# A change to a kernel

A Trainium2 kernel in Tile for eight cores. Each change is traced through the code before it is run; then its result is given, and at the end why.

## The inputs

From the reference program:

~~~python
D_MODEL = 1024
BATCH = 1
SEQ = 1024
DEPTH = 2
N_MIXERS = 2
EXPAND = 2
D_INNER = EXPAND * D_MODEL
CONF_KERNEL = 31
HEADDIM = 64
SSD_HEADS = D_INNER // HEADDIM
SSD_GROUPS = 4
D_STATE = 128
SSD_CONV = 5
CHUNK = 128
SSD_CONV_DIM = D_INNER + 2 * SSD_GROUPS * D_STATE
SSD_IN = D_INNER + SSD_CONV_DIM + 2 * SSD_HEADS
N_CONF_LAYERS = (DEPTH + 1) // 2
N_SSD_LAYERS = DEPTH // 2
EPS = 1e-5
kernel_name = "bidir_conformer_ssd_hybrid"
_drawn_inputs = setup_float32
def setup_float32(seed: int = 0) -> dict:
    key = jax.random.key(0)
    ks = jax.random.split(key, 20)
    f32 = jnp.float32
    NC, NS = N_CONF_LAYERS, N_SSD_LAYERS
    x = jax.random.normal(ks[0], (BATCH, SEQ, D_MODEL), f32)
    norm_w = 1.0 + 0.02 * jax.random.normal(ks[1], (DEPTH, D_MODEL), f32)
    final_norm_w = 1.0 + 0.02 * jax.random.normal(ks[2], (D_MODEL,), f32)
    cm_w_in = jax.random.normal(ks[3], (NC, D_MODEL, 3 * D_INNER), f32) * D_MODEL ** -0.5
    cm_dw_w = jax.random.normal(ks[4], (NC, CONF_KERNEL, D_INNER), f32) * CONF_KERNEL ** -0.5
    cm_dw_b = 0.02 * jax.random.normal(ks[5], (NC, D_INNER), f32)
    cm_ln_w = 1.0 + 0.02 * jax.random.normal(ks[6], (NC, D_INNER), f32)
    cm_ln_b = 0.02 * jax.random.normal(ks[7], (NC, D_INNER), f32)
    cm_w_out = jax.random.normal(ks[8], (NC, D_INNER, D_MODEL), f32) * D_INNER ** -0.5
    ssd_w_in = jax.random.normal(ks[9], (NS, D_MODEL, SSD_IN), f32) * D_MODEL ** -0.5
    ssd_conv_w = jax.random.normal(ks[10], (NS, SSD_CONV, SSD_CONV_DIM), f32) * SSD_CONV ** -0.5
    ssd_conv_b = 0.02 * jax.random.normal(ks[11], (NS, SSD_CONV_DIM), f32)
    u = jax.random.uniform(ks[12], (NS, 2, SSD_HEADS), f32)
    dt0 = jnp.exp(u * (math.log(0.1) - math.log(0.001)) + math.log(0.001))
    ssd_dt_bias = dt0 + jnp.log(-jnp.expm1(-dt0))
    ssd_A_log = jnp.log(jax.random.uniform(ks[13], (NS, 2, SSD_HEADS), f32, 1.0, 16.0))
    ssd_D = 1.0 + 0.1 * jax.random.normal(ks[14], (NS, SSD_HEADS), f32)
    ssd_norm_w = 1.0 + 0.02 * jax.random.normal(ks[15], (NS, D_INNER), f32)
    ssd_w_out = jax.random.normal(ks[16], (NS, D_INNER, D_MODEL), f32) * D_INNER ** -0.5
    return {"x": x, "norm_w": norm_w, "final_norm_w": final_norm_w,
            "cm_w_in": cm_w_in, "cm_dw_w": cm_dw_w, "cm_dw_b": cm_dw_b,
            "cm_ln_w": cm_ln_w, "cm_ln_b": cm_ln_b, "cm_w_out": cm_w_out,
            "ssd_w_in": ssd_w_in, "ssd_conv_w": ssd_conv_w, "ssd_conv_b": ssd_conv_b,
            "ssd_dt_bias": ssd_dt_bias, "ssd_A_log": ssd_A_log, "ssd_D": ssd_D,
            "ssd_norm_w": ssd_norm_w, "ssd_w_out": ssd_w_out}
def setup_float32(seed=0):
    import zlib
    import numpy as np
    out = dict(_drawn_inputs(seed))
    spreads = {}
    factors = {'final_norm_w': 2.783,
     'cm_dw_b': 3.303,
     'cm_ln_w': 5.369,
     'cm_ln_b': 6.457,
     'ssd_conv_b': 2.683,
     'ssd_norm_w': 3.952}
    for name, (base, spread) in spreads.items():
        noise = np.random.default_rng([zlib.crc32(name.encode()), seed]).standard_normal(out[name].shape)
        drawn = base * np.exp(spread * noise) if base else spread * noise
        out[name] = __import__('jax').numpy.asarray(drawn.astype(out[name].dtype))
    for name, factor in factors.items():
        out[name] = (out[name] * factor).astype(out[name].dtype)
    return out
def setup_inputs():
    return {k: jnp.asarray(v).astype(jnp.bfloat16) for k, v in setup_float32(0).items()}
~~~

## The kernel

This version passes the check below. Parts that the changes do not touch are left out, as marked.

~~~python
from contextlib import ExitStack
import concourse.bass as bass
from concourse import mybir
from concourse.replica_groups import PhysicalAddress, get_dma_mask_from_physical, logical_to_physical_core_id
BF = mybir.dt.bfloat16
F32 = mybir.dt.float32
ACT = mybir.ActivationFunctionType
ALU = mybir.AluOpType
ENG = mybir.EngineType
G = [list(range(8))]
EPS = 1e-5
def input_shard_spec():
    return {}
def kernel(tc, ins, outs):
    nc = tc.nc
    x = ins["x"][0]
    out = outs[0][0]
    sdma = nc.sync.dma_start
    gdma = nc.gpsimd.dma_start
    with (
        tc.sbuf_pool(name="const", bufs=1) as cp,
        tc.sbuf_pool(name="big", bufs=1) as bp,
        tc.sbuf_pool(name="work", bufs=2) as wp,
        tc.psum_pool(name="psum", bufs=1) as pp,
        tc.tile_pool(name="dram", bufs=1, space=bass.MemoryType.DRAM) as dp,
        ExitStack() as order,
    ):
        def k4(name, shape):
            return bp.tile(shape, BF, name=name, tag="k4", bufs=7)
        def k2(name, shape):
            return bp.tile(shape, BF, name=name, tag="k2", bufs=10)
        def k8(name, shape):
            return bp.tile(shape, BF, name=name, tag="k8", bufs=4)
        def ps_mm(name="mm"):
            return pp.tile([128, 512], F32, name=name, tag="mm", bufs=4)
        def ps_acc(name="acc"):
            return pp.tile([128, 512], F32, name=name, tag="acc", bufs=2)
        def ps_tp(name="tp"):
            return pp.tile([128, 1024], BF, name=name, tag="tp", bufs=2)
# ... lines 40 to 42 left out
        vecn = cp.tile([16, 128], BF, name="vecn")
# ... lines 44 to 57 left out
        wo1 = bp.tile([128, 16, 1024], BF, name="wo1", tag="k32", bufs=1)
        wo1src = ins["cm_w_out"][0].rearrange("(k p) n -> p k n", p=128)
        def wo1_load(n):
            sdma(out=wo1[:, :, n * 256:(n + 1) * 256], in_=wo1src[:, :, n * 256:(n + 1) * 256])
        wo1_load(0)
        dww = cp.tile([32, 256], BF, name="dww")
        nc.vector.memset(dww[:], 0.0)
        sdma(out=dww[0:31, :], in_=ins["cm_dw_w"][0][:, bass.ds(pid * 256, 256)])
        vec = cp.tile([38, 128], BF, name="vec")
# ... lines 67 to 77 left out
        rowb = cp.tile([128, 5, 4], BF, name="rowb")
# ... lines 79 to 81 left out
        warm = cp.tile([128, 512], BF, name="warm")
        nc.vector.memset(warm[:], 0.5)
        tdum = cp.tile([128, 1], F32, name="tdum")
        nc.scalar.activation(out=tdum[:], in_=warm[:, 0:1], func=ACT.Tanh)
        def keep_warm(n):
            ps = pp.tile([128, 512], F32, name="wps", tag="mm", bufs=4)
            for _ in range(n):
                nc.tensor.matmul(ps[:], lhsT=warm[:, 0:128], rhs=warm[:], start=True, stop=True)
        keep_warm(5)
        onesf = cp.tile([128, 128], F32, name="onesf")
        nc.gpsimd.memset(onesf[:], 1.0)
        identf = cp.tile([128, 128], F32, name="identf")
        nc.gpsimd.affine_select(out=identf[:], in_=onesf[:], compare_op=ALU.is_equal, fill=0.0, base=0,
                                pattern=[[-1, 128]], channel_multiplier=1)
        ident = cp.tile([128, 128], BF, name="ident")
        nc.vector.tensor_copy(out=ident[:], in_=identf[:])
        mhalf = cp.tile([128, 8], F32, name="mhalf")
        nc.gpsimd.memset(mhalf[:], -0.5)
        onemean = cp.tile([128, 1], BF, name="onemean")
        nc.vector.memset(onemean[:], 1.0 / 2048)
        onesb = cp.tile([128, 128], BF, name="onesb")
        nc.vector.memset(onesb[:], 1.0)
        hid = cp.tile([128, 32], BF, name="hid")
# ... lines 105 to 108 left out
        ss = cp.tile([128, 8], F32, name="ss")
        rs = cp.tile([128, 8], F32, name="rs")
        dgx = k2("dgx", [128, 8, 128])
        hnT = [k8(f"hnT{h}", [128, 8, 512]) for h in range(2)]
        def sq_act(t):
            nc.scalar.activation(out=junk[:], in_=xt[t // 2][:, t % 2, :], func=ACT.Square, accum_out=ss[:, t:t + 1])
        def sq_dve(t):
            v = xt[t // 2][:, t % 2, :]
            nc.vector.scalar_tensor_tensor(out=h1[:], in0=v, scalar=1.0, in1=v, op0=ALU.mult, op1=ALU.mult, accum_out=ss[:, t:t + 1])
        def fin_x(i):
            sl = slice(4 * i, 4 * i + 4)
            nc.vector.tensor_scalar(out=rs[:, sl], in0=ss[:, sl], scalar1=1.0 / 1024, scalar2=EPS, op0=ALU.mult, op1=ALU.add)
            nc.gpsimd.tensor_tensor(out=rs[:, sl], in0=rs[:, sl], in1=mhalf[:, 0:4], op=ALU.pow)
        def dg_x(t):
            nc.vector.tensor_scalar(out=dgx[:, t, :], in0=ident[:], scalar1=rs[:, t:t + 1], scalar2=None, op0=ALU.mult)
        junk = wp.tile([128, 1024], BF, name="junk", tag="junk", bufs=1)
        h1 = bp.tile([128, 1024], F32, name="h1")
        def xpose(half, lo, hi):
            for k in range(lo, hi):
                ps = ps_mm("tx")
                for t in range(4):
                    i = 4 * half + t
                    nc.tensor.matmul(ps[:, t * 128:(t + 1) * 128], lhsT=xt[i // 2][:, i % 2, k * 128:(k + 1) * 128],
                                     rhs=dgx[:, i, :], start=True, stop=True)
                if k % 2 == 0:
                    nc.vector.tensor_scalar(out=hnT[half][:, k, :], in0=ps[:], scalar1=vn[:, k:k + 1], scalar2=None, op0=ALU.mult)
                else:
                    nc.scalar.activation(out=hnT[half][:, k, :], in_=ps[:], func=ACT.Copy, scale=vn[:, k:k + 1])
        def proj(w, cb, half):
            ps = ps_mm()
            for k in range(8):
                nc.tensor.matmul(ps[:], lhsT=w[:, k, cb * 128:(cb + 1) * 128], rhs=hnT[half][:, k, :], start=(k == 0), stop=(k == 7))
            return ps
# ... lines 142 to 147 left out
        def glu(cb, half):
            pv = proj(wv[0], cb, half)
            pg = proj(wv[1], cb, half)
            th = wp.tile([128, 512], BF, name="th", tag="th")
            nc.scalar.activation(out=th[:], in_=pg[:], func=ACT.Tanh, scale=0.5)
            nc.vector.scalar_tensor_tensor(out=upad[cb][:, 15 + half * 512:15 + half * 512 + 512], in0=th[:], scalar=1.0,
                                           in1=pv[:], op0=ALU.add, op1=ALU.mult)
        def xpose_raw(t):
            pr = [pp.tile([128, w, 128], BF, name=f"tr{j}", tag=tag, bufs=b) for j, (tag, w, b) in enumerate((("mm", 5, 4), ("tp", 3, 2) if t < 2 else ("acc", 3, 2)))]
            for k in range(8):
                nc.tensor.transpose(pr[k // 5][:, k % 5, :], xt[t // 2][:, t % 2, k * 128:(k + 1) * 128], ident[:])
            return pr
        def evac_raw(t, pr):
            sl = slice(128 * t, 128 * t + 128)
            nc.vector.tensor_tensor(out=hnT[0][:, 0:5, sl], in0=pr[0][:], in1=vn[:, 0:5].unsqueeze(2).broadcast_to([128, 5, 128]), op=ALU.mult)
            for k in range(5, 8):
                nc.scalar.activation(out=hnT[0][:, k, sl], in_=pr[1][:, k - 5, :], func=ACT.Copy, scale=vn[:, k:k + 1])
        vps = pp.tile([128, 512], BF, name="vps0", tag="mm", bufs=4)
        nc.tensor.transpose(vps[:, 0:16], vecn[:], ident[0:16, 0:16])
        vn = cp.tile([128, 16], F32, name="vn")
# ... lines 168 to 185 left out
        def projg(cb):
            for k in range(8):
                nc.tensor.matmul(pg0[cb][:], lhsT=wv[1][:, k, cb * 128:(cb + 1) * 128], rhs=hnT[0][:, k, :], start=(k == 0), stop=(k == 7))
        projg(0)
        prb = pp.tile([128, 512], F32, name="prb", tag="tp", bufs=2)
# ... lines 191 to 193 left out
        rsb0 = wp.tile([128, 512], BF, name="rsb0", tag="yt", bufs=8)
# ... lines 195 to 200 left out
        def z00(lo, hi):
            for k in range(lo, hi):
                nc.tensor.matmul(pz0[:], lhsT=wv[2][:, k, 0:128], rhs=hnT[0][:, k, :], start=(k == 0), stop=(k == 7))
        def zscale(cb, pz):
            zt = zts[cb] = wp.tile([128, 512], BF, name="zt", tag="yt", bufs=8)
            nc.vector.tensor_tensor(out=zt[:], in0=pz[:], in1=rsb0[:], op=ALU.mult)
        def zsilu0(cb, src, half):
            nc.scalar.activation(out=zs[cb][:, half * 4:half * 4 + 4, :], in_=src[:].rearrange("p (s t) -> p s t", s=4), func=ACT.Silu)
        v0 = []
        def val0(cb):
            v = wp.tile([128, 512], BF, name="v0", tag="yt", bufs=8)
            nc.vector.tensor_tensor(out=v[:], in0=pv0[cb][:], in1=rsb0[:], op=ALU.mult)
            v0.append(v)
# ... lines 214 to 219 left out
        def gate0(cb):
            g = wp.tile([128, 512], BF, name="g0", tag="sg")
            nc.vector.tensor_tensor(out=g[:], in0=pg0[cb][:], in1=rsb0[:], op=ALU.mult)
            th = wp.tile([128, 512], BF, name="th", tag="th")
            nc.scalar.activation(out=th[:], in_=g[:], func=ACT.Tanh, scale=0.5)
            g0.append(th)
        def u0(cb):
            nc.vector.scalar_tensor_tensor(out=upad[cb][:, 15:527], in0=g0[cb][:], scalar=1.0, in1=v0[cb][:], op0=ALU.add, op1=ALU.mult)
# ... lines 228 to 234 left out
        vc = cp.tile([128, 38], F32, name="vc")
# ... lines 236 to 238 left out
        dwT = cp.tile([128, 2, 32], BF, name="dwT")
# ... lines 240 to 244 left out
        trile = cp.tile([128, 128], F32, name="trile")
        nc.gpsimd.affine_select(out=trile[:], in_=onesf[:], compare_op=ALU.is_ge, fill=0.0, base=0,
                                pattern=[[1, 128]], channel_multiplier=-1)
        trige = cp.tile([128, 128], F32, name="trige")
        nc.gpsimd.affine_select(out=trige[:], in_=onesf[:], compare_op=ALU.is_ge, fill=0.0, base=0,
                                pattern=[[-1, 128]], channel_multiplier=1)
        mask2 = cp.tile([128, 2, 128], BF, name="mask2")
        nc.gpsimd.tensor_copy(out=mask2[:, 0, :], in_=trile[:])
        nc.gpsimd.tensor_copy(out=mask2[:, 1, :], in_=trige[:])
        lsel = cp.tile([128, 2, 128], BF, name="lsel")
        nc.gpsimd.tensor_scalar(out=lsel[:], in0=mask2[:], scalar1=-1.0, scalar2=1.0, op0=ALU.mult, op1=ALU.add)
        snw = vc[:, 16:18]
        hb = cp.tile([128, 3], F32, name="hb")
        nc.vector.tensor_scalar(out=hb[:, 0:2], in0=vc[:, 36:38], scalar1=0.5, scalar2=None, op0=ALU.mult)
        nc.vector.tensor_scalar(out=hb[:, 2:3], in0=vc[:, 20:21], scalar1=0.5, scalar2=None, op0=ALU.mult)
        dwst = cp.tile([128, 2, 4, 8], BF, name="dwst")
# ... lines 261 to 264 left out
        wd = bp.tile([128, 2, 32, 32], BF, name="wd", tag="k5", bufs=1)
# ... lines 266 to 271 left out
        uds = [[dp.tile([128, w], BF, name=f"ud{cb}{i}") for i, w in enumerate((527, 529))] for cb in range(2)]
        def bounce(cb, part):
            sdma(out=uds[cb][part][:], in_=upad[cb][:, 527 * part:527 + 529 * part])
        def spread(cb, part, eng=nc.sync):
            for q in range(4):
                e = 527 - 8 * q
                dst, src = (usts[cb][32 * q:32 * q + 32, :, 0:e], uds[cb][0][:, 8 * q:527]) if part == 0 else (
                    usts[cb][32 * q:32 * q + 32, :, e:1032], uds[cb][1][:, 0:1032 - e])
                eng.dma_start(out=dst, in_=src.rearrange("(g c) t -> c g t", c=32))
        win2 = ins["ssd_w_in"][0].rearrange("(k p) n -> p k n", p=128)
        wzd = bp.tile([128, 8, 264], BF, name="wzd")
        for d in range(2):
            sdma(out=wzd[:, :, 256 + 4 * d:260 + 4 * d], in_=win2[:, :, bass.ds(pid * 4 + (5120 + 32 * d), 4)])
        xown = bp.tile([128, 1024], BF, name="xown")
        sdma(out=xown[:], in_=x[bass.ds(pid * 128, 128), :])
        wbc = bp.tile([128, 8, 128], BF, name="wbc")
        wx = bp.tile([128, 8, 256], BF, name="wx")
# ... lines 289 to 308 left out
        rowf = cp.tile([128, 20], F32, name="rowf")
        nc.vector.tensor_copy(out=rowf[:], in_=rowb[:].rearrange("p a b -> p (a b)"))
        arow = cp.tile([128, 8], F32, name="arow")
# ... lines 312 to 319 left out
        def conv31(cb):
            for half in range(2):
                ps = ps_acc("cv")
                for i in range(8):
                    for cg in range(4):
                        nc.tensor.matmul(ps[32 * cg:32 * cg + 32, :], lhsT=wd[:, cb, cg * 8 + i, :],
                                         rhs=usts[cb][:, cg, half * 512 + i:half * 512 + i + 512],
                                         start=(i == 0), stop=(i == 7), tile_position=(0, 32 * cg))
                nc.scalar.activation(out=us[cb][:, half * 4:half * 4 + 4, :], in_=ps[:].rearrange("p (s t) -> p s t", s=4),
                                     func=ACT.Identity, bias=vc[:, 18 + cb:19 + cb])
# ... lines 330 to 333 left out
        def z1(half, lo, hi):
            for k in range(lo, hi):
                nc.tensor.matmul((pz10, pz11)[half][:], lhsT=wv[2][:, k, 128:256], rhs=hnT[half][:, k, :], start=(k == 0), stop=(k == 7))
# ... lines 337 to 340 left out
        stl = cp.tile([128, 8, 4], F32, name="stl")
        str_ = cp.tile([128, 8, 4], F32, name="str_")
        epsr = cp.tile([128, 8, 4], F32, name="epsr")
        nc.vector.memset(epsr[:], 0.0)
        nc.vector.memset(epsr[:].rearrange("p s (c k) -> p (s c) k", k=2)[:, :, 1:2], EPS / 16)
        mrc = cp.tile([128, 128], BF, name="mrc")
# ... lines 347 to 365 left out
        with tc.collective(replica_groups=G, shared_outs=[t[:] for t in zr + ur] + [str_[:]], sems=5) as cc:
            parts = [(zr[0], zs[0]), (ur[0], us[0]), (ur[1], us[1]), (str_, stl), (zr[1], zs[1])]
            def send(i):
                r, m = parts[i]
                return cc.remote_dma_broadcast_einops(r[:], m[:], remote_sem=cc.sems[i], rearrange="R p S t -> S p R t")
            incs = [send(i) for i in range(4)]
            cc.wait_inc(cc.sems[3], incs[3], acquire=[str_[:]])
            lst = cp.tile([128, 4], F32, name="lst")
# ... lines 374 to 377 left out
            dgl = cp.tile([128, 128], BF, name="dgl")
# ... lines 379 to 382 left out
            rstd = cp.tile([128, 128], BF, name="rstd")
# ... lines 384 to 386 left out
            mrow = cp.tile([128, 128], BF, name="mrow")
# ... lines 388 to 395 left out
        dg = bp.tile([128, 3, 5, 128], BF, name="dg", tag="k5", bufs=1)
# ... lines 397 to 401 left out
        def ln_y(cb, q):
            yt = yts[cb, q] = wp.tile([128, 4, 128], BF, name="yt", tag="yt", bufs=8)
            nc.vector.tensor_tensor(out=yt[:], in0=ur[cb][:, 4 * q:4 * q + 4, :], in1=rstd[:].unsqueeze(1).broadcast_to([128, 4, 128]), op=ALU.mult)
        def ln_mm(cb, q):
            sl = slice(4 * q, 4 * q + 4)
            ps = ps_mm("ln")
            for j in range(4):
                s = 2 * (4 * q + j) + cb
                reg = ps[:, j * 128:(j + 1) * 128]
                nc.tensor.matmul(reg, lhsT=dgw[:, s, :], rhs=yts[cb, q][:, j, :], start=True, stop=False)
                nc.tensor.matmul(reg, lhsT=lnr[:, s * 128:(s + 1) * 128], rhs=mrow[:], start=False, stop=True)
            sg = wp.tile([128, 4, 128], BF, name="sg", tag="sg")
            nc.scalar.activation(out=sg[:], in_=ps[:].rearrange("p (a b) -> p a b", a=4), func=ACT.Silu)
            nc.vector.tensor_tensor(out=gT[:, cb, sl, :], in0=sg[:], in1=zr[cb][:, sl, :], op=ALU.mult)
# ... lines 416 to 423 left out
        def wo_mm(n, i):
            cb, r = i // 8, i % 8
            nc.tensor.matmul(po[n][:, 0:256], lhsT=gT[:, cb, r, :], rhs=wo1[:, 2 * r + cb, n * 256:(n + 1) * 256], start=(i == 0), stop=(i == 15))
        h1b = k2("h1b", [128, 1024])
        hs = [k2(f"hs{n}", [128, 2, 2, 128]) for n in range(2)]
        sq = cp.tile([128, 4], F32, name="sq")
        def h1_out(n):
            ns = slice(n * 256, (n + 1) * 256)
            nc.vector.tensor_tensor(out=h1b[:, ns], in0=po[n][:, 0:256], in1=xown[:, ns], op=ALU.add)
            nc.vector.tensor_tensor(out=h1[:, ns], in0=po[n][:, 0:256], in1=xown[:, ns], op=ALU.add)
            nc.scalar.activation(out=junk[:, 0:256], in_=h1[:, ns], func=ACT.Square, accum_out=sq[:, n:n + 1])
        def h1_t(n):
            tp = ps_tp("tph")
            for k in range(2):
                nc.tensor.transpose(tp[:, k * 128:(k + 1) * 128], h1b[:, (2 * n + k) * 128:(2 * n + k + 1) * 128], ident[:])
            nc.vector.tensor_tensor(out=hs[n // 2][:, n % 2], in0=tp[:, 0:256].rearrange("p (k t) -> p k t", k=2),
                                    in1=vn[:, 8 + 2 * n:10 + 2 * n].unsqueeze(2).broadcast_to([128, 2, 128]), op=ALU.mult)
# ... lines 441 to 449 left out
        def hrk(k):
            return hr[k // 4][:, (k % 4) // 2, :, k % 2, :]
        rsall = cp.tile([128, 8, 1], F32, name="rsall")
        rs1 = cp.tile([128, 1], F32, name="rs1")
        jb = [(half, ps_acc("pb")) for half in range(2)]
        def pj(job, n):
            half, ps = job
            for k in (2 * n, 2 * n + 1):
                nc.tensor.matmul(ps[:], lhsT=wbc[:, k, :], rhs=hrk(k)[:, half * 4:half * 4 + 4, :], start=(k == 0), stop=(k == 7))
        pd = []
        px = {}
        def dtx(n):
            if n == 0:
                pd.append(pp.tile([128, 512], F32, name="pd", tag="tp", bufs=2))
                px.update({(b, half): ps_mm("px") for b in range(2) for half in range(2)})
            ks = (2 * n, 2 * n + 1)
            for c in range(8):
                for k in ks:
                    nc.tensor.matmul(pd[0][:, 8 * c:8 * c + 8], lhsT=hrk(k)[:, c, :], rhs=wzd[:, k, 256:264], start=(k == 0 and c == 0), stop=(k == 7 and c == 7))
            if n < 3:
                for half in (1, 0):
                    xp(n, half)
        def xp(n, half):
            for b in range(2):
                for k in (2 * n, 2 * n + 1):
                    nc.tensor.matmul(px[b, half][:], lhsT=wx[:, k, b * 128:(b + 1) * 128], rhs=hrk(k)[:, half * 4:half * 4 + 4, :], start=(k == 0), stop=(k == 7))
                if n == 3:
                    nc.vector.tensor_tensor(out=rawx[:, b, 2 + half * 512:514 + half * 512], in0=px[b, half][:], in1=rsb[:, half * 512:(half + 1) * 512], op=ALU.mult)
        with tc.collective(replica_groups=G, shared_outs=[hr[0][:], hr[1][:], rsall[:]], sems=5) as cc:
            def send(n):
                return cc.remote_dma_broadcast_einops(hr[n // 2][:, n % 2], hs[n // 2][:, n % 2], remote_sem=cc.sems[n], repeat="R p k t -> S p R k t")
# ... lines 481 to 486 left out
            rsm = cp.tile([128, 1], F32, name="rsm")
# ... lines 488 to 494 left out
        wo2 = bp.tile([128, 16, 1024], BF, name="wo2")
# ... lines 496 to 498 left out
        fnw = bp.tile([128, 1024], BF, name="fnw")
        DI = bp.tile([128, 4, 128], BF, name="DI")
# ... lines 501 to 510 left out
        dum = cp.tile([128, 1], F32, name="dum")
        dtr = cp.tile([128, 2, 8, 4], F32, name="dtr")
        def zmm(c, func=ACT.Copy):
            ps = ps_mm("pz")
            for k in range(8):
                nc.tensor.matmul(ps[:, 0:256], lhsT=hrk(k)[:, c, :], rhs=wzd[:, k, 0:256], start=(k == 0), stop=(k == 7))
            nc.scalar.activation(out=zg[:, c, :], in_=ps[:, 0:256], func=func, scale=rsall[:, c, :])
        zheld = {}
        def zhold(c):
            ps = zheld[c] = ps_mm("pz")
            for k in range(8):
                nc.tensor.matmul(ps[:, 0:256], lhsT=hrk(k)[:, c, :], rhs=wzd[:, k, 0:256], start=(k == 0), stop=(k == 7))
        def zcopy(c):
            nc.scalar.activation(out=zg[:, c, :], in_=zheld[c][:, 0:256], func=ACT.Copy, scale=rsall[:, c, :])
        def zsilu(c):
            nc.scalar.activation(out=zg[:, c:c + 2, :], in_=zg[:, c:c + 2, :], func=ACT.Silu)
        Rd = [k8(f"Rd{d}", [128, 8, 512]) for d in range(2)]
        drs = [wp.tile([128, 128], BF, name="dr", tag="dr", bufs=8) for t in range(8)]
# ... lines 529 to 531 left out
        def rsrow(half):
            pr = pp.tile([128, 512], F32, name="pr", tag="tp", bufs=2)
            for t in range(4):
                nc.tensor.matmul(pr[:, t * 128:(t + 1) * 128], lhsT=onesb[:], rhs=drs[4 * half + t][:], start=True, stop=True)
            nc.scalar.activation(out=rsb[:, half * 512:(half + 1) * 512], in_=pr[:], func=ACT.Copy)
# ... lines 537 to 544 left out
                rsrow(0)
            else:
                nc.scalar.activation(out=dum[:], in_=onesf[:, 0:1], func=ACT.Softplus)
        sdma(out=wzd[:, :, 0:256], in_=win2[:, :, bass.ds(pid * 256, 256)])
        for c in range(4):
            sdma(out=wo2[:, 4 * c:4 * c + 4, :], in_=wo2src[:, 4 * c:4 * c + 4, :])
        sdma(out=fnw[:], in_=ins["final_norm_w"][:].partition_broadcast(128))
        late = bp.tile([128, 12, 1024], BF, name="late", tag="k32", bufs=1)
        Hin = late[:, 8:12, :].rearrange("p a (b d e) -> p (a b) d e", b=2, d=2)
        Mall = late[:, 0:8, :].rearrange("p c (d h t) -> p c d h t", d=2, h=4)
        for d in range(2):
            nc.gpsimd.memset(Hin[:, 0 if d == 0 else 7, d, :], 0.0)
        order.close()
        order.enter_context(tc.manual_schedule(engines=man | {ENG.DVE}))
        for job in jb:
            pj(job, 3)
        for half, ps in jb:
            nc.vector.tensor_tensor(out=rawb[:, 2 + half * 512:514 + half * 512], in0=ps[:], in1=rsb[:, half * 512:(half + 1) * 512], op=ALU.mult)
        dtx(3)
        nc.vector.tensor_tensor(out=dtr[:], in0=pd[0][:, 0:64].rearrange("p (c d j) -> p d c j", c=8, d=2),
                                in1=rsall[:, :, 0].unsqueeze(1).unsqueeze(3).broadcast_to([128, 2, 8, 4]), op=ALU.mult)
        nc.vector.tensor_tensor(out=dtr[:], in0=dtr[:], in1=rowf[:, 0:8].rearrange("p (d j) -> p d j", d=2).unsqueeze(2).broadcast_to([128, 2, 8, 4]), op=ALU.add)
        dt2 = dtr[:].rearrange("p d c j -> p (d c j)")
        dtv = cp.tile([128, 64], F32, name="dtv")
        av = cp.tile([128, 64], F32, name="av")
        def v4(t):
            return t[:].rearrange("p (d c j) -> p d c j", d=2, c=8)
        nc.scalar.activation(out=dtv[:], in_=dt2, func=ACT.Softplus)
        xp(3, 1)
        for d in range(2):
            nc.vector.tensor_tensor(out=v4(av)[:, d], in0=v4(dtv)[:, d], in1=arow[:, 4 * d:4 * d + 4].unsqueeze(1).broadcast_to([128, 8, 4]), op=ALU.mult)
        av16 = cp.tile([128, 64], BF, name="av16")
        nc.vector.tensor_copy(out=av16[:], in_=av[:])
        xp(3, 0)
        av8 = cp.tile([128, 64], BF, name="av8")
        nc.vector.tensor_tensor(out=av8[:], in0=av[:], in1=av16[:], op=ALU.subtract)
        corder = (3, 4, 2, 5, 1, 6, 0, 7)
        def rgen(c, d, eng):
            o = 32 * d + 4 * c
            eng.tensor_tensor(out=Rd[d][:, c, :].rearrange("p (h l) -> p h l", h=4), in0=mask2[:, d, :].unsqueeze(1).broadcast_to([128, 4, 128]),
                              in1=av16[:, o:o + 4].unsqueeze(2).broadcast_to([128, 4, 128]), op=ALU.mult)
        def rgen_act(c):
            for h in range(4):
                nc.scalar.activation(out=Rd[0][:, c, h * 128:(h + 1) * 128], in_=mask2[:, 0, :], func=ACT.Copy, scale=av[:, 4 * c + h:4 * c + h + 1])
        rgen(3, 0, nc.vector)
        for c in corder[:4]:
            rgen(c, 1, nc.gpsimd)
        bown = k2("bown", [128, 1024])
        Fc = cp.tile([128, 64], F32, name="Fc")
        wst = cp.tile([128, 64], F32, name="wst")
        dec = cp.tile([128, 64], F32, name="dec")
        expF = cp.tile([128, 64], F32, name="expF")
        def decays(_):
            pf = ps_mm("pf")
            for d in range(2):
                for i, a in enumerate((av16, av8)):
                    nc.tensor.matmul(pf[:, 32 * d:32 * d + 32], lhsT=mask2[:, d, :], rhs=a[:, 32 * d:32 * d + 32], start=(i == 0), stop=(i == 1))
            pt = ps_mm("pt")
            for i, a in enumerate((av16, av8)):
                nc.tensor.matmul(pt[:, 0:64], lhsT=onesb[:], rhs=a[:], start=(i == 0), stop=(i == 1))
            nc.vector.tensor_copy(out=Fc[:], in_=pf[:, 0:64])
            nc.vector.tensor_tensor(out=wst[:], in0=pt[:, 0:64], in1=Fc[:], op=ALU.subtract)
            return pt
        def decays2(pt):
            nc.scalar.activation(out=wst[:], in_=wst[:], func=ACT.Exp)
            nc.vector.tensor_tensor(out=wst[:], in0=wst[:], in1=dtv[:], op=ALU.mult)
            nc.scalar.activation(out=dec[:], in_=pt[:, 0:64], func=ACT.Exp)
            nc.scalar.activation(out=expF[:], in_=Fc[:], func=ACT.Exp)
        def bconv(half):
            ps = ps_acc("cv5")
            for t in range(5):
                nc.tensor.matmul(ps[:], lhsT=dg[:, 2, t, :], rhs=rawb[:, half * 512 + t:half * 512 + t + 512], start=(t == 0), stop=(t == 4))
            th = wp.tile([128, 512], BF, name="th", tag="th")
            xv = wp.tile([128, 512], BF, name="xv", tag="sg")
            nc.scalar.activation(out=th[:], in_=ps[:], func=ACT.Tanh, bias=hb[:, 2:2 + 1])
            nc.scalar.activation(out=xv[:], in_=ps[:], func=ACT.Identity, bias=hb[:, 2:2 + 1])
            nc.vector.scalar_tensor_tensor(out=bown[:, half * 512:(half + 1) * 512], in0=th[:], scalar=1.0, in1=xv[:], op0=ALU.add, op1=ALU.mult)
        bconv(0)
        Es, Xd = {}, {}
        def expo(c):
            pD = ps_acc("pD") if c in (0, 1, 5, 7) else ps_mm("pD")
            for d in range(2):
                nc.tensor.matmul(pD[:], lhsT=lsel[:, d, :], rhs=Rd[d][:, c, :], start=(d == 0), stop=(d == 1))
            E = Es[c] = wp.tile([128, 512], BF, name="E", tag="yt", bufs=8)
            nc.scalar.activation(out=E[:], in_=pD[:], func=ACT.Exp)
        rgen(4, 0, nc.vector)
        bconv(1)
        rgen(2, 0, nc.vector)
        bcT = k4("bcT", [128, 2, 1024])
        with tc.collective(replica_groups=G, shared_outs=[bcT[:]], sems=1, alternate_barrier_sems=True) as cc:
            for arm in tc.SwitchCoreId([ENG.Pool], n=128):
                for to in (arm.logical ^ 1, int(arm.logical)):
                    phys = logical_to_physical_core_id(to, arm.node_id_4)
                    pa = PhysicalAddress.from_phys(phys, node_id=arm.node_id_4)
                    cc.remote_dma(bcT[:, arm.logical % 2, :], bown[:], remote_sem=cc.sems[0], pid=pa.pnc, routing_id=pa.rid,
                                  dma_engine_mask=get_dma_mask_from_physical(arm.pa.phys, phys))
            cc.wait_inc(cc.sems[0], 32, acquire=[bcT[:]])
        for c in (1, 0, 6, 7):
            rgen(c, 1, nc.gpsimd)
        xch = k4("xch", [128, 2, 1024])
        def convx(b, half):
            ps = ps_acc("cv5x")
            for t in range(5):
                nc.tensor.matmul(ps[:], lhsT=dg[:, b, t, :], rhs=rawx[:, b, half * 512 + t:half * 512 + t + 512], start=(t == 0), stop=(t == 4))
            th = wp.tile([128, 512], BF, name="th", tag="th")
            xv = wp.tile([128, 512], BF, name="xv", tag="sg")
            nc.scalar.activation(out=th[:], in_=ps[:], func=ACT.Tanh, bias=hb[:, b:b + 1])
            nc.scalar.activation(out=xv[:], in_=ps[:], func=ACT.Identity, bias=hb[:, b:b + 1])
            nc.vector.scalar_tensor_tensor(out=xch[:, b, half * 512:(half + 1) * 512], in0=th[:], scalar=1.0, in1=xv[:], op0=ALU.add, op1=ALU.mult)
        xtm = k4("xtm", [128, 8, 256])
        btm = k2("btm", [128, 8, 128])
        cbs = k4("cbs", [128, 8, 2, 128])
        xw = [k4(f"xw{d}", [128, 8, 4, 64]) for d in range(2)]
        def cbmm(half):
            pcb = pp.tile([128, 512], F32, name="pcb", tag="tp", bufs=2)
            for i in range(4):
                cs = slice((4 * half + i) * 128, (4 * half + i + 1) * 128)
                nc.tensor.matmul(pcb[:, i * 128:(i + 1) * 128], lhsT=bcT[:, 0, cs], rhs=bcT[:, 1, cs], start=True, stop=True)
            cbt = wp.tile([128, 512], BF, name="cbt", tag="th")
            nc.scalar.activation(out=cbt[:], in_=pcb[:], func=ACT.Copy)
            nc.vector.tensor_tensor(out=cbs[:, 4 * half:4 * half + 4], in0=cbt[:].rearrange("p (a t) -> p a t", a=4).unsqueeze(2).broadcast_to([128, 4, 2, 128]),
                                    in1=mask2[:].unsqueeze(1).broadcast_to([128, 4, 2, 128]), op=ALU.mult)
        def mmul(c):
            nc.vector.tensor_tensor(out=Mall[:, c], in0=Es[c][:].rearrange("p (h t) -> p h t", h=4).unsqueeze(1).broadcast_to([128, 2, 4, 128]),
                                    in1=cbs[:, c].unsqueeze(2).broadcast_to([128, 2, 4, 128]), op=ALU.mult)
        def xdtm(c):
            xd = Xd[c] = wp.tile([128, 2, 4, 64], BF, name="xd", tag="xd", bufs=4)
            nc.gpsimd.tensor_tensor(out=xd[:], in0=xtm[:, c, :].rearrange("p (h e) -> p h e", h=4).unsqueeze(1).broadcast_to([128, 2, 4, 64]),
                                    in1=v4(dtv)[:, :, c, :].unsqueeze(3).broadcast_to([128, 2, 4, 64]), op=ALU.mult)
        def xtr(half):
            tpx = pp.tile([128, 1024], BF, name="tpx", tag="mm", bufs=4)
            for i in range(4):
                c = 4 * half + i
                for b in range(2):
                    o = i * 256 + b * 128
                    nc.tensor.transpose(tpx[:, o:o + 128], xch[:, b, c * 128:(c + 1) * 128], ident[:])
            if half:
                nc.vector.tensor_copy(out=xtm[:, 4:8, :], in_=tpx[:].rearrange("p (c f) -> p c f", c=4))
            else:
                nc.scalar.activation(out=xtm[:, 0:4, :], in_=tpx[:].rearrange("p (c f) -> p c f", c=4), func=ACT.Copy)
        def xw_fwd(lo, hi):
            nc.vector.tensor_tensor(out=xw[0][:, lo:hi].rearrange("p c h e -> p (c h) e"), in0=xtm[:, lo:hi, :].rearrange("p c (h e) -> p (c h) e", h=4),
                                    in1=wst[:, 4 * lo:4 * hi].unsqueeze(2).broadcast_to([128, 4 * (hi - lo), 64]), op=ALU.mult)
        def xw_bwd_hi(lo, hi):
            nc.vector.tensor_tensor(out=xw[1][:, lo:hi].rearrange("p c h e -> p (c h) e"), in0=xtm[:, lo:hi, :].rearrange("p c (h e) -> p (c h) e", h=4),
                                    in1=wst[:, 32 + 4 * lo:32 + 4 * hi].unsqueeze(2).broadcast_to([128, 4 * (hi - lo), 64]), op=ALU.mult)
        def xw_bwd(c):
            o = 32 + 4 * c
            nc.gpsimd.tensor_tensor(out=xw[1][:, c], in0=xtm[:, c, :].rearrange("p (h e) -> p h e", h=4),
                                    in1=wst[:, o:o + 4].unsqueeze(2).broadcast_to([128, 4, 64]), op=ALU.mult)
        sbw = [bp.tile([128, 256], BF, name=f"sbw{i}", tag="sbw", bufs=3) for i in range(7)]
        Sps, Spair = {}, []
        def smm(step, d, ps):
            c = step if d == 0 else 7 - step
            nc.tensor.matmul(ps, lhsT=btm[:, c, :], rhs=xw[d][:, c].rearrange("p h e -> p (h e)"), start=True, stop=True)
        def state(step):
            if step % 2:
                Sps[step] = Spair[0][:, 256:512]
            else:
                ps = ps_mm("sS")
                Spair[:] = [ps]
                Sps[step] = ps[:, 0:256]
            smm(step, 0, Sps[step])
        def state_b(step):
            ps = pp.tile([128, 512], F32, name="sT", tag="tp", bufs=2)
            smm(step, 1, ps[:, 0:256])
            dst = Hin[:, 6, 1, :] if step == 0 else sbw[step][:]
            nc.scalar.activation(out=dst, in_=ps[:, 0:256], func=ACT.Copy)
        Dh = {}
        def chain(step, d):
            eng = nc.vector if d == 0 else nc.gpsimd
            c = step if d == 0 else 7 - step
            cn = c + 1 if d == 0 else c - 1
            o = 32 * d + 4 * c
            if step == 0:
                if d == 0:
                    nc.vector.tensor_copy(out=Hin[:, 1, 0, :], in_=Sps[0])
                return
            dh = wp.tile([128, 256], BF, name=f"dh{d}", tag=f"dh{d}", bufs=1)
            Dh[step, d] = dh
            eng.tensor_tensor(out=dh[:].rearrange("p (h e) -> p h e", h=4), in0=Hin[:, c, d, :].rearrange("p (h e) -> p h e", h=4),
                              in1=dec[:, o:o + 4].unsqueeze(2).broadcast_to([128, 4, 64]), op=ALU.mult)
            if d == 1:
                chain2(step, d)
        def chain2(step, d):
            eng = nc.vector if d == 0 else nc.gpsimd
            cn = step + 1 if d == 0 else 6 - step
            eng.tensor_tensor(out=Hin[:, cn, d, :], in0=Dh[step, d][:], in1=Sps[step] if d == 0 else sbw[step][:], op=ALU.add)
        ysd = k4("ysd", [128, 8, 2, 128])
        ysum = cp.tile([128, 8], F32, name="ysum")
        Ops, Y2, YG = {}, {}, {}
        SEQ = """c1 d0 R5 c3 R1 c0 d1 E3 p0 t1 w6 b1 c2 T0 r6 W5 W4 r0 r7 E4 l3 b0 T1 t0 E2 T2 T3 B1 f2 E5 i4 E1 S0 S1 H0 E6 S2 S3 h1 M4 B2 k1 h2 E0 E7 k2 g7 B3 W3 m3 h3 k3 M3 X3 W2 P4
               O3 T4 G3 Y3 B4 X4 S4 S5 h4 Q2 M2 W1 X2
               O4 D3 T5 Y4 k4 Z3 B5 h5 Q5 M5
               O2 T6 D4 F3 Y2 k5 Z4 S6 B6 X5 h6 M0 Q0 X0
               O5 D2 F4 X1 Y5 k6 M1 Z2 Q1
               O0 D5 F2 X6 Y0 M6 Z5 Q6
               O1 D0 F5 X7 [ x0 Y1 M7 Z0 Q7
               O6 D1 F0 Y6 Z1
               O7 F1 D6 x1 Y7 Z6
               D7 F6 Z7 F7 x2"""
        def outp(c):
            cs = slice(c * 128, (c + 1) * 128)
            pyo = ps_mm("pyo")
            nc.tensor.matmul(pyo[:], lhsT=bcT[:, 1, cs], rhs=Hin[:, c].rearrange("p d e -> p (d e)"), start=True, stop=True)
            pyd = ps_acc("pyd")
            Ops[c] = (pyo, pyd)
        def yoff(c):
            yo = Y2[c] = wp.tile([128, 2, 4, 64], BF, name="yo", tag="yo")
            nc.vector.tensor_tensor(out=yo[:], in0=Ops[c][0][:].rearrange("p (d h e) -> p d h e", d=2, h=4),
                                    in1=v4(expF)[:, :, c, :].unsqueeze(3).broadcast_to([128, 2, 4, 64]), op=ALU.mult)
        def ydiag(c):
            pyd = Ops[c][1]
            for h in range(4):
                hs_ = slice(h * 64, (h + 1) * 64)
                nc.tensor.matmul(pyd[:, hs_], lhsT=DI[:, h, :], rhs=xtm[:, c, hs_], start=True, stop=False)
                for d in range(2):
                    nc.tensor.matmul(pyd[:, hs_], lhsT=Mall[:, c, d, h, :], rhs=Xd[c][:, d, h, :], start=False, stop=False)
                for d in range(2):
                    nc.tensor.matmul(pyd[:, hs_], lhsT=ident[:], rhs=Y2[c][:, d, h, :], start=False, stop=(d == 1))
        def yfin(c):
            yg = YG[c] = wp.tile([128, 256], BF, name="yg", tag="yg", bufs=4)
            nc.vector.tensor_tensor(out=yg[:], in0=Ops[c][1][:, 0:256], in1=zg[:, c, :], op=ALU.mult)
        def ytr(c):
            yg = YG[c]
            jk = wp.tile([128, 256], BF, name="jk", tag="jk", bufs=1)
            nc.scalar.activation(out=jk[:], in_=yg[:], func=ACT.Square, accum_out=ysum[:, c:c + 1])
            pyt = ps_tp("pyt")
            for b in range(2):
                nc.tensor.transpose(pyt[:, b * 128:(b + 1) * 128], yg[:, b * 128:(b + 1) * 128], ident[:])
            for b in range(2):
                if c == 7:
                    nc.vector.tensor_scalar(out=ysd[:, c, b, :], in0=pyt[:, b * 128:(b + 1) * 128], scalar1=snw[:, b:b + 1], scalar2=None, op0=ALU.mult)
                else:
                    nc.scalar.activation(out=ysd[:, c, b, :], in_=pyt[:, b * 128:(b + 1) * 128], func=ACT.Copy, scale=snw[:, b:b + 1])
        def bchunks(_):
            tpb = ps_tp("tpb")
            for c in range(8):
                nc.tensor.transpose(tpb[:, c * 128:(c + 1) * 128], bcT[:, 0, c * 128:(c + 1) * 128], ident[:])
            nc.scalar.activation(out=btm[:], in_=tpb[:].rearrange("p (c t) -> p c t", c=8), func=ACT.Copy)
        dpt = []
        ops = {"d": lambda i: dpt.append(decays(i)) if i == 0 else decays2(dpt[0]), "a": rgen_act, "Q": lambda i: zmm(i, ACT.Silu), "G": zsilu, "r": lambda i: rgen(i, 0, nc.gpsimd), "R": lambda i: rgen(i, 0, nc.vector), "c": lambda i: convx(i // 2, i % 2), "p": bchunks, "b": cbmm, "t": xtr, "w": lambda i: xw_bwd_hi(i, i + 2), "P": zmm, "l": zhold, "m": zcopy, "S": state, "T": state_b, "E": expo, "X": xdtm, "M": mmul, "O": outp, "Y": yoff, "D": ydiag, "Z": yfin, "F": ytr, "W": xw_bwd,
               "H": lambda i: chain(i, 0), "B": lambda i: chain(i, 1), "f": lambda i: xw_fwd(0, i), "i": lambda i: xw_fwd(2, i), "h": lambda i: chain(i, 0), "k": lambda i: chain2(i, 0), "g": lambda i: xw_fwd(4, i)}
        yr = k4("yr", [128, 8, 2, 128])
        ysr = cp.tile([128, 8], F32, name="ysr")
        seq = SEQ.split()
        cut = seq.index("[")
        for op in seq[:cut]:
            ops[op[0]](int(op[1]))
        with tc.collective(replica_groups=G, shared_outs=[yr[:], ysr[:]], sems=2) as cc:
            groups = ((3, 4, 2, 5), (0, 1), (6, 7))
            def sendy(step):
                for arm in tc.SwitchCoreId([ENG.Pool], n=128):
                    me = arm.logical % 8
                    peers = [logical_to_physical_core_id(arm.logical - me + r, arm.node_id_4) for r in range(8)]
                    for c in groups[step]:
                        pa = PhysicalAddress.from_phys(peers[c], node_id=arm.node_id_4)
                        cc.remote_dma(yr[:, me], ysd[:, c], remote_sem=cc.sems[0], pid=pa.pnc, routing_id=pa.rid,
                                      dma_engine_mask=get_dma_mask_from_physical(arm.pa.phys, peers[c]))
                    if step == 2:
                        cc.wait_inc(cc.sems[0], sum(get_dma_mask_from_physical(p, peers[me]).bit_count() for p in peers), acquire=[yr[:]])
            ops["x"] = sendy
            for op in seq[cut + 1:]:
                ops[op[0]](int(op[1]))
            n1 = cc.remote_dma_broadcast_einops(ysr[:].unsqueeze(2), ysum[:].unsqueeze(2), remote_sem=cc.sems[1], rearrange="R p S t -> S p R t")
            cc.wait_inc(cc.sems[1], n1, acquire=[ysr[:]])
        keep_warm(1)
        yrf = yr[:].rearrange("p r c t -> p (r c) t")
        pieces = [(0, 512), (512, 896), (896, 1024)]
        po = [ps_acc("pq0"), ps_acc("pq1"), ps_mm("pq2")]
        for n, (lo, hi) in enumerate(pieces):
            for s in range(16):
                nc.tensor.matmul(po[n][:, 0:hi - lo], lhsT=yrf[:, s, :], rhs=wo2[:, s, lo:hi], start=(s == 0), stop=(s == 15))
        t2 = cp.tile([128, 4], F32, name="t2")
        nc.vector.reduce_sum(out=t2[:, 0:1], in_=ysr[:], axis=mybir.AxisListType.X)
        nc.vector.tensor_scalar(out=t2[:, 0:1], in0=t2[:, 0:1], scalar1=1.0 / 2048, scalar2=EPS, op0=ALU.mult, op1=ALU.add)
        nc.gpsimd.tensor_tensor(out=t2[:, 1:2], in0=t2[:, 0:1], in1=mhalf[:, 0:1], op=ALU.pow)
        sq3 = cp.tile([128, 4], F32, name="sq3")
        nc.vector.memset(sq3[:, 3:4], EPS)
        ob = k2("ob", [128, 1024])
        gat = late[:, 0:7, :]
        gst = cp.tile([128, 7, 4], F32, name="gst")
        nc.vector.memset(gst[:], 1.0)
        rso = cp.tile([128, 16], F32, name="rso")
        perm = (0, 2, 3, 4, 5, 1, 6, 7)
        parts = ((1, 3), (3, 6), (6, 7), (7, 8))
        def rows_out(n):
            lo, hi = pieces[n]
            nc.vector.scalar_tensor_tensor(out=h1[:, lo:hi], in0=po[n][:, 0:hi - lo], scalar=t2[:, 1:2], in1=h1[:, lo:hi], op0=ALU.mult, op1=ALU.add)
            nc.scalar.activation(out=junk[:, 0:hi - lo], in_=h1[:, lo:hi], func=ACT.Square, scale=1.0 / 32, accum_out=sq3[:, n:n + 1])
            nc.vector.tensor_tensor(out=ob[:, lo:hi], in0=h1[:, lo:hi], in1=fnw[:, lo:hi], op=ALU.mult)
        def rscale(lo, hi, src, split=False):
            nc.vector.reduce_sum(out=rso[:, lo:hi], in_=src, axis=mybir.AxisListType.X)
            cuts = [lo, lo + 1, hi] if split and hi - lo > 1 else [lo, hi]
            for a, b in zip(cuts, cuts[1:]):
                nc.gpsimd.tensor_tensor(out=rso[:, 8 + a:8 + b], in0=rso[:, a:b], in1=mhalf[:, a:b], op=ALU.pow)
        def scale(r):
            src = ob[:] if r == 0 else gat[:, r - 1, :]
            nc.vector.tensor_scalar(out=obs[:] if r == 0 else src, in0=src, scalar1=rso[:, 8 + r:9 + r], scalar2=None, op0=ALU.mult)
        obs = k2("obs", [128, 1024])
        rows_out(0)
        with tc.collective(replica_groups=G, shared_outs=[gat, gst[:]], sems=12) as cc:
            for step in range(5):
                for arm in tc.SwitchCoreId([ENG.Pool], n=128):
                    me = arm.logical % 8
                    peers = [logical_to_physical_core_id(arm.logical - me + r, arm.node_id_4) for r in range(8)]
                    masks = [get_dma_mask_from_physical(p, peers[0]) for p in peers]
                    bits = [sum(masks[r].bit_count() for r in perm[slice(*g)]) for g in parts]
                    to = PhysicalAddress.from_phys(peers[0], node_id=arm.node_id_4)
                    pos = perm.index(me)
                    g = int(pos > 2) + int(pos > 5) + int(pos > 6)
                    def put(dst, src, k):
                        cc.remote_dma(dst, src, remote_sem=cc.sems[4 * k + g], pid=to.pnc, routing_id=to.rid, dma_engine_mask=masks[me])
                    if me == 0:
                        if step == 0:
                            cc.wait_entry_barrier(synchronizes=[gat, gst[:]])
                        else:
                            lo, hi = parts[step - 1]
                            cc.wait_inc(cc.sems[4 + step - 1], bits[step - 1], acquire=[gst[:, lo - 1:hi - 1]])
                            for k in (0, 2):
                                cc.wait_inc(cc.sems[4 * k + step - 1], bits[step - 1], acquire=[gat[:, lo - 1:hi - 1, (k // 2) * 512:(k // 2) * 512 + 512]])
                    elif step == 0:
                        put(gat[:, pos - 1, 0:512], ob[:, 0:512], 0)
                    elif step == 1:
                        put(gst[:, pos - 1, :], sq3[:], 1)
                        put(gat[:, pos - 1, 512:1024], ob[:, 512:1024], 2)
                if step == 0:
                    rows_out(1)
                    rows_out(2)
                    rscale(0, 1, sq3[:].unsqueeze(1))
                    scale(0)
                else:
                    lo, hi = parts[step - 1]
                    rscale(lo, hi, gst[:, lo - 1:hi - 1], split=step == 1)
                    for r in ((1,), (2,), (3, 4, 5), (6, 7))[step - 1]:
                        scale(r)
        for arm in tc.SwitchCoreId([ENG.SP], n=128):
            if arm.logical % 8 == 0:
                for r in range(8):
                    sdma(out=out[perm[r] * 128:(perm[r] + 1) * 128, :], in_=obs[:] if r == 0 else gat[:, r - 1, :])
~~~

## The check

Each version is built for the chip and then run in the instruction-level simulator with its race detector on. The run must end, and the outputs must be finite and agree with the reference within bounds. A version can fail by a data race, a semaphore race, a deadlock, NaN or inf, wrong values, a read of memory that it has not written, or a refusal by the build. The simulator fills memory that was never written with NaN and refuses most reads of bytes that still belong to an earlier tile. Tile gives a tile its slot at its first write; tiles of one tag take their slots in the order in which the code first writes them, while other ready work may be reordered; a deadlock over slots is found when the kernel is built.

## Change 1, to the kernel above

~~~diff
--- before.py
+++ after.py
@@ -742,7 +742,7 @@
                O1 D0 F5 X7 [ x0 Y1 M7 Z0 Q7
                O6 D1 F0 Y6 Z1
                O7 F1 D6 x1 Y7 Z6
-               D7 F6 Z7 F7 x2"""
+               D7 F6 x2 Z7 F7"""
         def outp(c):
             cs = slice(c * 128, (c + 1) * 128)
             pyo = ps_mm("pyo")
~~~

### Trace

1. The diff has one hunk, in the string `SEQ`. The last row `D7 F6 Z7 F7 x2` becomes `D7 F6 x2 Z7 F7`. So `sendy(2)` is now traced before `yfin(7)` and `ytr(7)`. Touched: `ysd` chunks 6 and 7, `yr`, `cc.sems[0]`, `ysum[:, 7:8]`, the tags `yg` and `tp`. No shape, tag count or semaphore number changes.

2. What does `x2` execute? `ops["x"] = sendy` and `int("2")` give `sendy(2)`. `groups = ((3, 4, 2, 5), (0, 1), (6, 7))`, so step 2 takes c = 6 and c = 7. Each arm of `tc.SwitchCoreId([ENG.Pool], n=128)` issues `cc.remote_dma(yr[:, me], ysd[:, c], remote_sem=cc.sems[0], ...)` for both, then, because `step == 2`, a `wait_inc` on `cc.sems[0]` acquiring `yr[:]`. The local reads are `ysd[:, 6]` and `ysd[:, 7]`.

3. Who writes the chunks sent? The only printed writer of `ysd` is `ytr(c)`, through `ysd[:, c, b, :]` for b = 0, 1. The order of the F tokens is F3, F4, F2, F5, F0, F1, F6, F7.
First send: `x0` takes 3, 4, 2, 5, and F3, F4, F2, F5 all stand before it; F5 is two tokens before X7 in the row ending `[ x0 ...`. That closes.
Middle send: `x1` takes 0 and 1. F0 is in the row `O6 D1 F0 Y6 Z1`, and F1 is in `O7 F1 D6 x1`, before `x1`. That closes.
Last send: `x2` takes 6 and 7. F6 is directly before it, which covers chunk 6. F7 now comes two tokens after it.

4. Could another instruction have filled `ysd[:, 7]` under that name? The tile comes from `ysd = k4("ysd", [128, 8, 2, 128])`, 4096 bytes per partition, with no memset in the printed lines. Chunk 7 is bytes 3584 to 4095 of each partition. F0 to F6 write bytes 0 to 3583 only, as the index `ysd[:, c, b, :]` shows. Nothing reaches chunk 7 before F7.

5. Would dependency tracking move F7 ahead of the send? Dependencies follow the traced order of accesses. With the read traced first, `ytr(7)`'s two DVE writes, `nc.vector.tensor_scalar(out=ysd[:, c, b, :], ...)`, become writes after a read. The edge therefore runs from the DMA to the writes and holds F7 back until the DMA has read. No edge makes the DMA wait for F7. The reversed hazard is not an unordered pair, so a race report is not the natural first symptom.

6. What do those bytes hold? The tag `k4` has 7 slots. The printed tiles alone are bcT, xch, xtm, cbs, xw0, xw1, ysd and yr, eight of them, and other users may stand in lines left out. Either `ysd`'s slot had an earlier tenant, in which case chunk 7 still belongs to that tile, or it had none, in which case it holds the NaN fill. Both are a read of bytes that `ysd` never wrote. Which of the two applies rests on left-out lines, but the class does not.

7. Does the new order block for ever? The Pool wait counts increments from all peers on `cc.sems[0]`, the sum of mask bits. The number of sends per destination is unchanged: each core sends one chunk to each r across the three steps. No send that the wait counts needs Z7 or F7, and Z7 and F7 use DVE, PE and ACT. The Trainium skill's architecture page says that engines have their own instruction streams and meet only through semaphores, so Pool waiting does not by itself stop Z7. No cycle appears.

8. `ysum[:, 7:8]` is written in F7 by `accum_out`. Its broadcast, `n1 = cc.remote_dma_broadcast_einops(ysr..., ysum...)`, is after the token loop, so F7 still precedes it. `Z7` still precedes `F7`, so `YG[7]` exists. `yr` is read only later, by `yrf` in the output matmuls. These places are sound.

9. Were the read let through, `yr[:, me]` on logical core 7 would receive the stale chunk from every sender, and its 128 rows would be wrong or NaN. That lies downstream of the read itself, which the simulator refuses.

10. Ranking: the read of `ysd[:, 7]` by `sendy(2)` precedes its only writer on every schedule and on every core, and it is met before any output exists. Garbage or NaN in core 7's rows would come later. The forecast is a refused read of unwritten or foreign bytes.

Verdict before the run: it reads memory that it has not written, or goes out of bounds (chance of passing: 2 in 100).

### Result

The version read memory that it had not written, or went out of bounds.

~~~text
concourse.bass_interp.WorkerFailure: Worker process crashed during simulation: 1 (exit code 1), 3 (exit code 1), 4 (exit code 1), 5 (exit code 1), 6 (exit code 1), 8 (exit code 1)
Worker 1 raised RuntimeError: Attempt to read data for sbuf tensor ysd_1527 (id: 150) accessed memory that's potentially conflicting with
- xch_1514 (line 29, id: 138)
(The other workers' errors are in this exception's `raised`, and on stderr.)
~~~

## Trying a fix

Steps 3 and 6 found it: `x2` sends `ysd[:, 7]` before `F7` writes it. `ysd_1527` is that source, and `xch_1514` is the slot's earlier tenant, made by `k4` at line 29. Chunk 6 may leave early; chunk 7 needs its own send after `F7`.

~~~diff
--- before.py
+++ after.py
@@ -743,5 +743,5 @@
                O6 D1 F0 Y6 Z1
                O7 F1 D6 x1 Y7 Z6
-               D7 F6 x2 Z7 F7"""
+               D7 F6 x2 Z7 F7 x3"""
         def outp(c):
             cs = slice(c * 128, (c + 1) * 128)
@@ -793,5 +793,5 @@
             ops[op[0]](int(op[1]))
         with tc.collective(replica_groups=G, shared_outs=[yr[:], ysr[:]], sems=2) as cc:
-            groups = ((3, 4, 2, 5), (0, 1), (6, 7))
+            groups = ((3, 4, 2, 5), (0, 1), (6,), (7,))
             def sendy(step):
                 for arm in tc.SwitchCoreId([ENG.Pool], n=128):
@@ -802,5 +802,5 @@
                         cc.remote_dma(yr[:, me], ysd[:, c], remote_sem=cc.sems[0], pid=pa.pnc, routing_id=pa.rid,
                                       dma_engine_mask=get_dma_mask_from_physical(arm.pa.phys, peers[c]))
-                    if step == 2:
+                    if step == 3:
                         cc.wait_inc(cc.sems[0], sum(get_dma_mask_from_physical(p, peers[me]).bit_count() for p in peers), acquire=[yr[:]])
             ops["x"] = sendy
~~~

`x2` now reads only chunk 6, written by `F6`, and `x3` reads chunk 7 after `F7`. Every core still sends once to each of eight peers, so the announced sum of mask bits is unchanged, and it is declared once, after the last send. The new risk is one more Pool switch in the collective, of the kind that `x0` and `x1` already use; a second hidden fault looks unlikely. Chance of passing: 93 in 100.

The patched version passed the check.

The run confirms that chunk 7 sent after `F7` passes, with chunk 6 still sent before `Z7`; the patched version was not run on a chip. It cures the fault. Given up is the early send of chunk 7, at the price of a fourth Pool switch. `x0` and `x1` already follow their writers, so no other place needs mending.

## Why change 1 failed

The check's description gives the rule that most reads of bytes that still belong to an earlier tile are refused. Tile orders accesses as they are traced, so a writer traced later cannot come before that read. Until the change, the row `D7 F6 Z7 F7 x2` put both writers before the send. By the code a chip would be harmed too (not run): every core would send leftover bytes to the core with `me` equal to 7, whose output rows would be wrong.

The trace in hindsight. Steps 3 and 4 decided it, and step 5 gives the right direction of the dependency. Step 3 is false in one detail that changes nothing: F5 stands directly before X7, not two tokens before it.

Step 7 is false in "The Pool wait counts increments": `cc.wait_inc` by default executes nothing and holds no engine; it makes this core's later accesses to `yr` wait for the count. Its conclusion of no cycle stands by the code, because no send that the wait counts needs `Z7` or `F7`; the refused read ended the run, so no run tests it for this order.

The result settles the doubt that step 6 left, in favour of an earlier tenant. It thereby narrows step 9's "wrong or NaN": the bytes belonged to another tile and were not a slot that never had a tenant.

To carry over. When a send, or a writer of what it sends, is moved within an operation string, expand each token to its chunk indices and check that every chunk sent has its writer earlier in the traced order, because a later write is ordered only after the read.
